# A change to a kernel

A Trainium2 kernel in raw Bass. Each change is traced through the code before it is run; then its result is given, and at the end why.

## The inputs

From the reference program:

~~~python
D_MODEL = 1024
BATCH = 1
SEQ = 256
DEPTH = 2
CTX_LEN = 256
GRID_W = 64
RMS_EPS = 1e-6
L2_EPS = 1e-6
ROPE_THETA = 10000.0
Q_BLOCK = 128
HEAD_DIM = 64
ATTN_SCALE = HEAD_DIM ** -0.5
DIFF_HEADS = 4
DIFF_V_DIM = 2 * HEAD_DIM
GQA_Q_HEADS = 8
GQA_KV_HEADS = 2
GQA_REP = GQA_Q_HEADS // GQA_KV_HEADS
DIFF_QK_W = DIFF_HEADS * 2 * HEAD_DIM
DIFF_V_W = DIFF_HEADS * DIFF_V_DIM
GQA_Q_W = GQA_Q_HEADS * HEAD_DIM
GQA_KV_W = GQA_KV_HEADS * HEAD_DIM
ATTN_SPLIT_IDX = (DIFF_QK_W, 2 * DIFF_QK_W, 2 * DIFF_QK_W + DIFF_V_W,
                  2 * DIFF_QK_W + DIFF_V_W + GQA_Q_W,
                  2 * DIFF_QK_W + DIFF_V_W + GQA_Q_W + GQA_KV_W)
ATTN_IN_W = 2 * DIFF_QK_W + DIFF_V_W + GQA_Q_W + 2 * GQA_KV_W
ATTN_OUT_W = DIFF_V_W + GQA_Q_W
GDN_HEADS = 8
GDN_HEAD_DIM = 128
GDN_W = GDN_HEADS * GDN_HEAD_DIM
GDN_CONV_K = 4
GDN_CONV_LEFT = 2
GDN_CHUNK = 64
GDN_IN_W = 4 * GDN_W + 4 * GDN_HEADS
FFN_HIDDEN = -(-8 * D_MODEL // (3 * 256)) * 256
~~~

The reference program's inputs, by name, type and shape:

~~~text
x: float32 [1, 256, 1024]
c: float32 [1, 1024]
ctx: float32 [1, 256, 1024]
c_ctx: float32 [1024]
ada_w: float32 [2, 1024, 6144]
ada_b: float32 [2, 6144]
norm_g: float32 [2, 4, 1024]
attn_w_in: float32 [1, 1024, 2304]
attn_w_out: float32 [1, 1024, 1024]
diff_lambda: float32 [1, 4, 64]
diff_subln_g: float32 [1, 128]
gqa_qk_g: float32 [1, 2, 64]
gdn_w_in: float32 [1, 1024, 4128]
gdn_conv_w: float32 [1, 4, 3072]
gdn_a_log: float32 [1, 2, 8]
gdn_dt_bias: float32 [1, 2, 8]
gdn_norm_g: float32 [1, 128]
gdn_w_out: float32 [1, 1024, 1024]
ffn_w_gate_up: float32 [2, 1024, 5632]
ffn_w_down: float32 [2, 2816, 1024]
~~~

## The kernel

This version passes the check below. Parts that the changes do not touch are left out, as marked.

~~~python
from contextlib import ExitStack
import numpy as np
import concourse.bass as bass
from concourse import mybir
F32 = mybir.dt.float32
F32R = mybir.dt.float32r
BF16 = mybir.dt.bfloat16
ALU = mybir.AluOpType
ACT = mybir.ActivationFunctionType
AXIS_X = mybir.AxisListType.X
P = 128
D = 1024
KT = D // P
# ... lines 14 to 85 left out
GDN_STEPS = ([("ab", 0)] + [("k", h) for h in range(GH)] + [("v", h) for h in range(GH)]
             + [(kind, h) for h in range(GH) for kind in "qz"])
WHOLE_AT = 1 + 2 * GH
CONV_TILES = [s for s in GDN_STEPS if s[0] in "kvq"]
CONV_CHANNEL = {"q": 0, "k": GH, "v": 2 * GH}
DOWN_PARTS = ((0, 8), (8, 16), (16, FT))
# ... lines 92 to 113 left out
def ada_after(phase, step):
    if phase == "start":
        return list(range(16))
    pair = lambda base, m: [base + 2 * m, base + 2 * m + 1]
    if phase == "qkv" and step % 2:
        return pair(16, step // 2)
    if phase == "att" and step in ADA_UNITS:
        return pair(34, ADA_UNITS.index(step))
    if phase == "gate0" and step in ADA_GATES:
        return pair(34 + 2 * len(ADA_UNITS), ADA_GATES.index(step))
    if phase in ADA_GAPS:
        a = ADA_GAPS[phase] + sum(GAP_COUNTS[:step])
        return list(range(a, a + GAP_COUNTS[step]))
    return []
# ... lines 128 to 134 left out
    first, last = ada_edges(n)
    before = [ada_batch(n) - 1] if first and ada_batch(n) > 1 else []
# ... lines 137 to 144 left out
    for layer in range(2):
# ... lines 146 to 155 left out
def backbone(nc, x, c, ctx, c_ctx, ada_w, ada_b, norm_g, attn_w_in, attn_w_out, diff_lambda,
             diff_subln_g, gqa_qk_g, gdn_w_in, gdn_conv_w, gdn_a_log, gdn_dt_bias, gdn_norm_g,
             gdn_w_out, ffn_w_gate_up, ffn_w_down, tables, out):
    with ExitStack() as stack:
# ... lines 160 to 164 left out
        def place(name, shape, dtype=F32):
# ... lines 166 to 169 left out
        N_RAW, N_SPLIT = 8, 3
        xT = place("xT", [KT, T])
        H_BASE = top[0]
        h_both = place("h_both", [2, KT, T], F32R)
        h_hi, h_lo = h_both[:, 0], h_both[:, 1]
        W_BASE = top[0]
        h_work = at("h_work", [KT, T], F32, H_BASE + KT * T * 4)
# ... lines 177 to 180 left out
        BIG = top[0]
# ... lines 182 to 191 left out
        gates = place("gates", [13, 4, 2 * GH])
# ... lines 193 to 207 left out
        ident, ones = tab[:, C_IDENT:C_IDENT + P], tab[:, C_ONES:C_ONES + P]
# ... lines 209 to 216 left out
        act_hi = at("act_hi", [FT, T], F32R, BIG)
        act_lo = at("act_lo", [FT, T], F32R, BIG + FT * T * 4)
# ... lines 219 to 272 left out
        pre_rstd, pre_sq, _ = norm_views("pre", BIG + 73728)
        post_views = [norm_views("post0", BIG + 73728), norm_views("post1", H_BASE + 16384),
                      norm_views("post2", BIG + 73728)]
        y_views = [at("y0", [KT, T], F32, BIG), at("y1", [KT, T], F32, H_BASE),
                   at("y2", [KT, T], F32, BIG)]
# ... lines 278 to 283 left out
        done_at = {}
        y_acc_parts, x_parts, scaled_parts = [sem("y_acc_ctx")], [sem("x_ctx_updated")], [sem("post_ctx_scaled")]
        sq_parts, pre_parts, h32_parts = [sem("pre_sq_ctx_ready")], [sem("pre_ctx_scaled")], [sem("h32_ctx_ready")]
        hi_parts, h_parts = [sem("h_hi_ctx_ready")], [sem("h_ctx_ready")]
# ... lines 288 to 296 left out
        rows_ready, mods_ready = sem("rows_ready"), sem("mods_ready")
# ... lines 298 to 300 left out
        y_acc_ready, x_updated = sem("y_acc_ready"), sem("x_updated")
# ... lines 302 to 327 left out
        if LAST_SUB < 2:
            chunks = [k for k in chunks if k[0] == "ada" or k[0] in ("qkv", "attout") or k[1] == 0]
        where = {key: n for n, key in enumerate(chunks)}
        split_chunks = [key for key in chunks if key[0] != "ada" and key[0] != "gdnout"
                        and not (key[0] == "gdn" and key[1] in "qz")]
# ... lines 333 to 338 stand in the diff
            j = (n - LATE) % (N_SPLIT + 1)
            if n in SPARE:
                slot = SPARE[n]
            elif n < LATE:
                slot = turns % N_SPLIT
# ... lines 344 to 353 left out
        def ahead(key, stop=None):
# ... lines 355 to 359 left out
        for n, key in enumerate(chunks):
# ... lines 361 to 365 left out
        def wait_product(eng, job):
            eng.wait_ge(products_done, done_at[job])
        def wait_evacuated(eng, job):
            bank, turn = turn_of[job]
            eng.wait_ge(evacuated[bank], turn)
        def release(ins, job):
            ins.then_inc(evacuated[turn_of[job][0]], 1)
        def bank(job):
            return banks[turn_of[job][0]]
        def chunk_shape(key):
            if key[0] == "down" and key[1] == 0:
                a, b = DOWN_PARTS[key[3]]
                return b - a, P
            return KT, 2 * 2 * GH if key[:2] == ("gdn", "ab") else P
        def mod_col(layer, part, k, s):
            return mods[:, layer, part, k, s:s + 1]
# ... lines 382 to 385 left out
        y_acc_parts.append(y_acc_ready)
        x_parts.append(x_updated)
        scaled_parts.append(post_scaled)
        sq_parts.append(pre_sq_ready)
        pre_parts.append(pre_scaled)
# ... lines 391 to 404 stand in the diff
            if i == 0:
                wait_evacuated(eng, ("x", k))
# ... lines 407 to 420 left out
        CONV_LEFT = 2
# ... lines 422 to 481 left out
        def core_jobs():
            jobs = [("T32", 0)]
# ... lines 484 to 494 left out
            jobs += scan_jobs(3, None, ("KS", "VN"))
            for hq in range(2):
                jobs += [("O", 3, d, hq) for d in range(2)] + [("read", 2 * hq + m) for m in range(2)]
            return jobs
        def gdn_tensor(pe, take, finish, project, project_together, project_whole, to_tokens, turn_rows):
# ... lines 500 to 510 stand in the diff
            def decays(bank_list):
                dsts = [take(("E",) + b, "extra") for b in bank_list]
                for i in range(4):
                    for (c, d, hq), dst in zip(bank_list, dsts):
# ... lines 515 to 528 left out
            FOUR = [(d, q) for q in range(2) for d in range(2)]
            def off_diagonal(half):
                jobs = [("Z32", d, half, q) for d, q in FOUR]
                dsts = [take(job, "extra") for job in jobs]
# ... lines 533 to 872 left out
        def gdn_vector(dve, link, split_to, take_mods):
# ... lines 874 to 1021 left out
            for job in core_jobs():
                kind = job[0]
                if kind == "T32":
                    half = job[1]
                    for d, q in [(d, q) for q in range(2) for d in range(2)]:
# ... lines 1027 to 1032 left out
                        if q == d:
# ... lines 1034 to 1036 left out
                            last = nc.vector.tensor_tensor(
# ... lines 1038 to 1048 left out
                elif kind == "KQ":
# ... lines 1050 to 1052 left out
                    for d in range(2):
                        decay = attn_of(c, d, hq)
                        last = nc.vector.tensor_tensor(decay, shaped_as(units(bank(job)), decay), decay, ALU.mult)
                    release(last, job)
                elif kind == "KS":
# ... lines 1058 to 1060 left out
                    for i in range(4):
                        h = 4 * hq + i
                        last = nc.vector.scalar_tensor_tensor(
# ... lines 1064 to 1066 left out
                elif kind == "S":
# ... lines 1068 to 1072 left out
                    else:
                        dve.wait_ge(state_decayed, decayed_at[s, d, hq])
                        ins = nc.vector.tensor_tensor(state[:, slots, :], units(bank(job)), state[:, slots, :], ALU.add)
                    release(ins, job)
                elif kind == "O":
# ... lines 1078 to 1082 left out
                    else:
                        wait_evacuated(dve, ("O", s - 1, 1 - d, hq))
                        ins = nc.vector.tensor_tensor(dst, dst, units(bank(job)), ALU.add)
# ... lines 1086 to 1173 left out
        def _(pe):
            jobs = [0]
            def finish(ins, job):
                jobs[0] += 1
                done_at[job] = jobs[0]
                ins.then_inc(products_done, 1)
            def take(job, ring="work"):
                b = RINGS[ring][taken[ring] % len(RINGS[ring])]
                taken[ring] += 1
                if used[b]:
                    pe.wait_ge(evacuated[b], used[b])
                used[b] += 1
                turn_of[job] = (b, used[b])
                return banks[b]
# ... lines 1188 to 1217 left out
            def three(dst, stationary, moving, kk, first, last, before=None):
                for k in kk:
                    if before:
                        before(k)
                    for a, b in ((0, 0), (0, 1), (1, 0)):
                        m = nc.tensor.matmul(dst, stationary(a, k), moving(b, k),
                                             start=(first and k == kk[0] and a == b == 0),
                                             stop=(last and k == kk[-1] and a == 1))
                return m
# ... lines 1227 to 1247 left out
            def weights(key):
                slot = weight_slots(key)
                return lambda part, k: slot[part][:, k, :]
# ... lines 1251 to 1259 left out
            def project_together(first_of, lo, keys, widths=(P, P), ring="work"):
                dsts = [take(key, ring)[0:width, lo:T] for key, width in zip(keys, widths)]
                ws = [weights(key) for key in keys]
                for k in range(KT):
                    pe.wait_ge(h_ready, first_of * KT + k + 1)
                    for key, dst, w, width in zip(keys, dsts, ws, widths):
                        for a, b in ((0, 0), (0, 1), (1, 0)):
                            m = nc.tensor.matmul(dst, w(a, k)[:, 0:width], (h_hi, h_lo)[b][:, k, lo:T],
                                                 start=(k == a == b == 0), stop=(k == KT - 1 and a == 1))
                        if k == KT - 1:
                            finish(m, key)
# ... lines 1271 to 1296 left out
            def to_tokens(job, src, ring="work"):
                width = src.shape[0]
# ... lines 1299 to 1303 left out
            def pre_norm(i):
                lo = first_token(i)
                dst = take(("pre", i), "side")
                for k in range(KT):
                    pe.wait_ge(pre_sq_ready, i * KT + k + 1)
                    m = nc.tensor.matmul(dst[:, lo:T], ones, pre_sq[:, k % 4, lo:T],
                                         start=(k == 0), stop=(k == KT - 1))
                    finish(m, ("pre_sq", i, k))
                done_at[("pre", i)] = jobs[0]
            def post_norm(i):
                lo = first_out(i)
                pe.wait_ge(y_acc_ready, (i + 1) * KT)
                dst = take(("post", i), "side")
                finish(nc.tensor.matmul(dst[:, lo:T], ones, post_views[i][2][:, lo:T],
                                        start=True, stop=True), ("post", i))
            def attention_out():
                def heads_there(k):
                    pe.wait_ge(o_hi_ready, k + 1)
# ... lines 1322 to 1369 stand in the diff
                together = [("gate", layer, n) for n in range(3 if layer else HELD)]
                if layer:
# ... lines 1372 to 1374 left out
                for n in range(1, 2 * FT):
# ... lines 1376 to 1381 left out
                    ada(ada_after(f"gate{layer}", n))
                    if layer and n in LATE_AT:
                        turn_late(TURNED_LATE[3 + LATE_AT.index(n)])
# ... lines 1385 to 1391 stand in the diff
                        def hidden_there(k):
                            pe.wait_ge(act_hi_ready, k + 1)
                            pe.wait_ge(act_lo_ready, k + 1)
                        last = three(dst, lambda p, k: w(p, k - a), lambda p, k: (act_hi, act_lo)[p][:, k, :],
# ... lines 1396 to 1401 stand in the diff
                    pe.wait_ge(diag_ready, 1)
                    m = nc.tensor.matmul(dst, ones, gate_diag[:, 4 * job[1]:4 * job[1] + 4, :], start=True, stop=True)
# ... lines 1404 to 1410 left out
            def down_by_token():
                for half in range(2):
                    dsts = [take(("z", half, t)) for t in range(LAT // P)]
                    def add(t, k, w, a, b):
                        return nc.tensor.matmul(dsts[t], (late_hi, late_lo)[a][:, k, t * P:(t + 1) * P], w[b][:, k % 2, :],
                                                start=(k == a == b == 0), stop=(k == FT - 1 and a == 1))
# ... lines 1417 to 1513 left out
            for n in range(len(ATT_UNITS) + TURN_LAG + 2):
# ... lines 1515 to 1521 left out
                if n in SUBLN_AT:
                    h = SUBLN_AT.index(n)
                    wait_evacuated(pe, ("o", h))
                    finish(nc.tensor.matmul(take(("o_stat", h)), ones, o_sq, start=True, stop=True),
# ... lines 1526 to 1537 stand in the diff
                pre_norm(3)
                for job in TURNED_LATE[:3]:
# ... lines 1540 to 1542 left out
        def _(act):
# ... lines 1544 to 1549 left out
            def split_to(n):
                while splits[0] <= n:
                    m = splits[0]
                    key = split_chunks[m]
                    if hi_before(m) is not None:
                        wait_product(act, split_job(split_chunks[hi_before(m)]))
                    wait_raw(act, key)
                    tiles, w = chunk_shape(key)
                    nc.scalar.activation(w_hi[hi_slot(m)][:, 0:tiles, 0:w], raw_slot(key)[:, 0:tiles, 0:w],
                                         ACT.Copy).then_inc(w_hi_ready, 1)
                    splits[0] += 1
            def preload_logs():
                nc.scalar.preload_act_table_set("natural_log_exp_and_others")
            def rstd(dst, src, job, scale):
                wait_product(act, job)
                link(nc.scalar.activation(dst, src, ACT.Ln, bias=eps, scale=scale))
                release(nc.scalar.activation(dst, dst, ACT.Exp, scale=-0.5), job)
            def pre_norm(i):
                lo = first_token(i)
                layer, part = i // 2, 3 * (i % 2)
                for k in range(KT):
                    x_ready(act, i, k)
                    if k >= 4:
                        wait_product(act, ("pre_sq", i, k - 4))
                    nc.scalar.activation(pre_sq[:, k % 4, lo:T], xT[:, k, lo:T],
                                         ACT.Square).then_inc(pre_sq_ready, 1)
# ... lines 1576 to 1579 left out
                act.wait_ge(mods_ready, layer * 4 + (3 if part else 1))
                for k in range(KT + 1):
                    if k < KT:
                        act.wait_ge(pre_scaled, i * KT + k + 1)
                        for s in range(lo // CTX, 2):
                            a, b = STREAMS[s]
                            last = nc.scalar.activation(h_work[:, k, a:b], h_work[:, k, a:b],
                                                        ACT.Identity, scale=mod_col(layer, part + 1, k, s),
                                                        bias=mod_col(layer, part, k, s))
                        last.then_inc(h32_ready, 1)
                    for m in {0: [0], 1: []}.get(k, [k - 1]):
                        act.wait_ge(h32_ready, i * KT + m + 1)
# ... lines 1592 to 1667 stand in the diff
                wait_product(act, ("y", i, m))
                if m >= 2:
                    act.wait_ge(y_acc_ready, i * KT + m - 1)
                src = bank(("y", i, m))
                if m == 0:
                    act.wait_ge(mods_ready, i // 2 * 4 + (4 if i % 2 else 2))
                nc.scalar.activation(post_views[i][1][:, m % 2, lo:T], src[:, lo:T], ACT.Square)
                for s in range(lo // CTX, 2):
                    a, b = STREAMS[s]
                    last = nc.scalar.activation(y_views[i][:, m, a:b], src[:, a:b], ACT.Copy,
                                                scale=mod_col(i // 2, 3 * (i % 2) + 2, m, s))
                release(last, ("y", i, m))
            def post_norm(i):
                lo = first_out(i)
                rstd(post_views[i][0][:, lo:T], bank(("post", i))[:, lo:T], ("post", i), 1.0 / D)
# ... lines 1683 to 1686 left out
            def ffn(layer):
                i = 2 * layer + 1
                lo = first_token(i)
                for n in range(2 * FT):
# ... lines 1691 to 1693 left out
                    if layer:
# ... lines 1695 to 1699 left out
                        if n % 2:
# ... lines 1701 to 1704 left out
                            nc.scalar.activation(late_hi[:, n // 2, :], a_tmp[:, j % 2, lo:T],
                                                 ACT.Copy).then_inc(act_hi_ready, 1)
# ... lines 1707 to 1717 left out
                    else:
                        wait_evacuated(act, key)
                        nc.scalar.activation(act_hi[:, n // 2, lo:T], a_tmp[:, j % 2, lo:T],
                                             ACT.Copy).then_inc(act_hi_ready, 1)
                preload_logs()
                if layer:
                    square_by_token()
# ... lines 1725 to 1731 stand in the diff
                    if c < FT // 2 - 1:
                        continue
                    for t in range(LAT // P):
# ... lines 1735 to 1737 left out
                        if half:
                            act.wait_ge(y_bias, 1)
                            act.wait_ge(y_squared, 3 + t)
                            link(nc.scalar.activation(y_scale[:, t:t + 1], y_sums[:, 1, t:t + 1], ACT.Ln,
                                                      bias=y_rest[:, t:t + 1], scale=1.0 / D))
                            nc.scalar.activation(y_scale[:, t:t + 1], y_scale[:, t:t + 1], ACT.Exp,
                                                 scale=-0.5).then_inc(y_rstd, 1)
# ... lines 1745 to 1791 left out
            for n in range(len(ATT_UNITS) + TURN_LAG + 2):
                if n < len(ATT_UNITS):
                    tile, qb = ATT_UNITS[n]
                    for m in range(2):
# ... lines 1796 to 1799 left out
                        release(nc.scalar.activation(probs[:, n % PROB_RING, m, 0:keys_of(qb)],
                                                     bank(("s", n, m))[:, 0:keys_of(qb)], ACT.Exp,
                                                     bias=stats[:, n % 4, m:m + 1],
                                                     accum_out=stats[:, n % 4, 2 + m:3 + m]), ("s", n, m))
                if TURN_LAG < n <= len(ATT_UNITS) + TURN_LAG and ATT_UNITS[n - TURN_LAG - 1][1] == 3:
                    tile = ATT_UNITS[n - TURN_LAG - 1][0]
                    src = bank(("o", tile))
# ... lines 1807 to 1824 left out
                if n in SUBLN_AT:
                    h = SUBLN_AT.index(n)
                    rstd(o_sq, bank(("o_stat", h)), ("o_stat", h), 1.0 / P)
                if n >= SPLIT_OUT_AT:
# ... lines 1829 to 1837 stand in the diff
                pre_norm(3)
                ffn(1)
        @block.vector
        def _(dve):
# ... lines 1842 to 1847 left out
            def split_to(n):
                while splits[0] <= n:
                    m = splits[0]
                    key = split_chunks[m]
                    tiles, w = chunk_shape(key)
                    dve.wait_ge(w_hi_ready, m + 1)
                    nc.vector.tensor_tensor(w_lo[where[key] % N_RAW][:, 0:tiles, 0:w], raw_slot(key)[:, 0:tiles, 0:w],
                                            w_hi[hi_slot(m)][:, 0:tiles, 0:w].bitcast(F32),
                                            ALU.subtract).then_inc(w_lo_ready, 1)
                    splits[0] += 1
# ... lines 1858 to 1875 left out
            def ada(ids):
                for n in ids:
                    before, after = ada_turns(n)
                    for batch in before:
                        take_mods(batch)
                    if ada_edges(n)[1]:
                        rows_out(n)
                    for batch in after:
                        take_mods(batch)
# ... lines 1885 to 1893 left out
            def pre_norm(i):
                lo = first_token(i)
                split_to(split_no[FIRST_CHUNK[i]] + 1)
                wait_evacuated(dve, ("pre", i))
                for k in range(KT + AHEAD):
                    if k < KT and i:
                        scale_x(i, k)
                    if k >= AHEAD:
                        m = k - AHEAD
                        dve.wait_ge(h_hi_ready, i * KT + m + 1)
                        nc.vector.tensor_tensor(h_lo[:, m, lo:T], h_work[:, m, lo:T],
# ... lines 1905 to 1967 stand in the diff
                acc, sq = post_views[i][2][:, lo:T], post_views[i][1][:, m % 2, lo:T]
                wait_evacuated(dve, ("y", i, m))
                if m == 0:
                    nc.vector.tensor_copy(acc, sq).then_inc(y_acc_ready, 1)
                else:
                    dve.wait_ge(y_acc_ready, i * KT + m)
                    nc.vector.tensor_tensor(acc, acc, sq, ALU.add).then_inc(y_acc_ready, 1)
            def post_norm(i):
                lo = first_out(i)
                wait_evacuated(dve, ("post", i))
                for k in range(KT + 1):
                    if k < KT:
                        nc.vector.tensor_tensor(y_views[i][:, k, lo:T], y_views[i][:, k, lo:T],
                                                post_views[i][0][:, lo:T], ALU.mult).then_inc(post_scaled, 1)
                    if k:
                        dve.wait_ge(post_scaled, i * KT + k)
                        nc.vector.tensor_tensor(xT[:, k - 1, lo:T], y_views[i][:, k - 1, lo:T], xT[:, k - 1, lo:T],
                                                ALU.add).then_inc(x_updated, 1)
            def ffn(layer):
                i = 2 * layer + 1
                lo = first_token(i)
                for n in range(2 * FT):
# ... lines 1990 to 2010 left out
                    ada(ada_after(f"gate{layer}", n))
                if layer:
                    finish_by_token()
# ... lines 2014 to 2020 stand in the diff
                    split_to(ahead(("down", 1, half, c)))
# ... lines 2022 to 2028 left out
                    if half == 0:
                        nc.vector.tensor_scalar(y_rest, y_sums[:, 0, :], 1.0 / D, RMS_EPS, ALU.mult,
                                                ALU.add).then_inc(y_bias, 1)
                dve.wait_ge(y_gated_ready, 4)
                for t, half in TOKENS:
                    wait_evacuated(dve, ("xt", t, half))
                    dve.wait_ge(y_rstd, t + 1)
                    nc.vector.scalar_tensor_tensor(out=rows(out_sb[:, t], half), in0=rows(y_gated[:, t], half),
                                                   scalar=y_scale[:, t:t + 1], in1=rows(x_tok[:, t], half),
                                                   op0=ALU.mult, op1=ALU.add).then_inc(out_ready, 1)
# ... lines 2039 to 2118 left out
            for n in range(len(ATT_UNITS) + TURN_LAG + 2):
# ... lines 2120 to 2135 left out
                    split_o(h)
                if n >= SPLIT_OUT_AT:
# ... lines 2138 to 2146 stand in the diff
                    split_out(split_to, 2, m)
                    sum_y(2, m)
                post_norm(2)
                pre_norm(3)
# ... lines 2151 to 2201 left out
        def _(sp):
# ... lines 2203 to 2230 left out
            for n, key in enumerate(chunks):
# ... lines 2232 to 2249 left out
                elif key[0] == "attout":
# ... lines 2251 to 2253 left out
                    for g in range(GQA_KV):
                        src = rest[g * (KT - DIFF_HEADS) * HEAD:(g + 1) * (KT - DIFF_HEADS) * HEAD, :]
                        sp.dma_start(slot[g * HEAD:(g + 1) * HEAD, DIFF_HEADS:KT, :],
                                     src.rearrange("(r d) m -> d r m", d=HEAD)).then_inc(done, 16)
                else:
                    src = source(key)
                    dst = slot.rearrange("p (t a) m -> p t (a m)", t=2) if key[0] == "ada" or key[:2] == ("down", 1) else slot
                    sp.dma_start(dst[:, 0:src.shape[1], 0:src.shape[2]], src).then_inc(done, 16)
# ... lines 2262 to 2264 left out
                sp.dma_start(out[0, t * P:(t + 1) * P, cols], out_sb[:, t, cols]).then_inc(out_stored, 16)
            sp.wait_ge(out_stored, 16 * len(TOKENS))
# ... lines 2267 to 2272 stand in the diff
AHEAD = 3
LATE_AT, COPIED_AT = (10, 12, 14), (4, 5, 6, 12, 14, 16)
# ... lines 2275 to 2279 left out
    if key[0] in ("ada", "gate", "down", "qkv", "gdn"):
# ... lines 2281 to 2300 left out
~~~

## The check

Each version is built for the chip and then run in the instruction-level simulator with its race detector on. The run must end, and the outputs must be finite and agree with the reference within bounds. A version can fail by a data race, a semaphore race, a deadlock, NaN or inf, wrong values, a read of memory that it has not written, or a refusal by the build. The simulator fills memory that was never written with NaN and refuses most reads of bytes that still belong to an earlier tile.

## Change 1, to the kernel above

~~~diff
--- before.py
+++ after.py
@@ -333,6 +333,7 @@
         split_no = {key: n for n, key in enumerate(split_chunks)}
         LATE = split_no[("gate", 1, 0)]
         SPARE = {split_no["attout", m]: N_SPLIT + 1 + m - 3 for m in range(3, KT)}
+        SPARE.update({split_no["gdn", "k", n]: N_SPLIT - 1 + n for n in range(2, 4)})
         SPARE.update({split_no["gate", 0, n]: N_SPLIT + 1 + n - 3 for n in range(3, HELD + 2)})
         hi_slots, hi_users, last_user, turns = [], [], {}, 0
         for n in range(len(split_chunks)):
@@ -391,14 +392,16 @@
         h32_parts.append(h32_ready)
         hi_parts.append(h_hi_ready)
         h_parts.append(h_ready)
-        def part_no(i, k, s):
-            return k + 1 + (i * KT if s else 0)
-        def y_job(m, s):
-            return ("y" if s else "yc", 0, m)
-        def post_job(s):
-            return ("post" if s else "postc", 0)
-        def pre_job(s):
-            return ("pre" if s else "prec", 1)
+        def norm_no(j, k, s):
+            return (j if s else j - 1) * KT + k + 1
+        def acc_no(i, m, s):
+            return i * KT + m + 1 if s or i == 0 else KT + 1
+        def y_job(i, m, s):
+            return ("y" if s else "yc", i, m)
+        def post_job(i, s):
+            return ("post" if s else "postc", i)
+        def pre_job(j, s):
+            return ("pre" if s else "prec", j)
         def token_cols(s):
             return slice(*STREAMS[s])
         def x_ready(eng, i, k):
@@ -500,11 +503,9 @@
             def step(n):
                 kind, h = GDN_STEPS[n]
                 key = ("gdn", kind, h)
-                if n == 0:
-                    project_together(2, 0, [("gdn",) + GDN_STEPS[m] for m in range(2)], (chunk_shape(key)[1], P), "gdn")
-                elif n >= WHOLE_AT:
+                if n >= WHOLE_AT:
                     project_whole(key)
-                elif n > 1:
+                elif n >= DELTA_HELD:
                     project(key, key, 0, "gdn")
             def pick(g, row):
                 return ident[32 * g:32 * g + 32, 32 * g + row:32 * g + row + 1].to_broadcast([BLOCK, P])
@@ -1322,48 +1323,86 @@
                     pe.wait_ge(o_lo_ready, k + 1)
                 for s in range(2):
                     for m in range(KT):
-                        w = weights(("attout", m))
-                        finish(three(take(y_job(m, s))[:, token_cols(s)], w, lambda part, k: (h_hi, h_lo)[part][:, k, token_cols(s)],
-                                     range(KT), True, True, before=heads_there if m == s == 0 else None), y_job(m, s))
+                        w, job = weights(("attout", m)), y_job(0, m, s)
+                        finish(three(take(job)[:, token_cols(s)], w,
+                                     lambda part, k: (h_hi, h_lo)[part][:, k, token_cols(s)],
+                                     range(KT), True, True, before=heads_there if m == s == 0 else None), job)
                         if s and m == 0:
-                            post_part(0)
+                            post_part(0, 0)
                         if s and m == 4:
-                            pre_part(0)
-            def post_part(s):
-                pe.wait_ge(y_acc_parts[s], KT)
-                dst = take(post_job(s), "side")
-                finish(nc.tensor.matmul(dst[:, token_cols(s)], ones, post_views[0][2][:, token_cols(s)],
-                                        start=True, stop=True), post_job(s))
-            def pre_part(s):
-                dst = take(pre_job(s), "side")
+                            pre_part(1, 0)
+            def post_part(i, s):
+                pe.wait_ge(y_acc_parts[s], acc_no(i, KT - 1, s))
+                dst = take(post_job(i, s), "side")
+                finish(nc.tensor.matmul(dst[:, token_cols(s)], ones, post_views[i][2][:, token_cols(s)],
+                                        start=True, stop=True), post_job(i, s))
+            def pre_step(j, s, k):
+                if k == 0:
+                    take(pre_job(j, s), "side")
+                pe.wait_ge(sq_parts[s], norm_no(j, k, s))
+                m = nc.tensor.matmul(bank(pre_job(j, s))[:, token_cols(s)], ones, pre_sq[:, k % 4, token_cols(s)],
+                                     start=(k == 0), stop=(k == KT - 1))
+                finish(m, ("held_sq", j, s, k))
+                done_at[pre_job(j, s)] = jobs[0]
+            def pre_part(j, s):
                 for k in range(KT):
-                    pe.wait_ge(sq_parts[s], part_no(1, k, s))
-                    m = nc.tensor.matmul(dst[:, token_cols(s)], ones, pre_sq[:, k % 4, token_cols(s)],
-                                         start=(k == 0), stop=(k == KT - 1))
-                    finish(m, ("held_sq", s, k))
-                done_at[pre_job(s)] = jobs[0]
+                    pre_step(j, s, k)
+            def held_step(j, dsts, ws, s, k):
+                pe.wait_ge(h_parts[s], norm_no(j, k, s))
+                for key in dsts:
+                    width = dsts[key].shape[0]
+                    for a, b in ((0, 0), (0, 1), (1, 0)):
+                        m = nc.tensor.matmul(dsts[key][:, token_cols(s)], ws[key](a, k)[:, 0:width],
+                                             (h_hi, h_lo)[b][:, k, token_cols(s)],
+                                             start=(k == a == b == 0), stop=(k == KT - 1 and a == 1))
+                    if s and k == KT - 1:
+                        finish(m, key)
             def gates_held():
                 held = [("gate", 0, n) for n in range(HELD)]
                 dsts, ws = {}, {}
-                def add(keys, s, k):
-                    pe.wait_ge(h_parts[s], part_no(1, k, s))
-                    for key in keys:
-                        for a, b in ((0, 0), (0, 1), (1, 0)):
-                            m = nc.tensor.matmul(dsts[key][:, token_cols(s)], ws[key](a, k), (h_hi, h_lo)[b][:, k, token_cols(s)],
-                                                 start=(k == a == b == 0), stop=(k == KT - 1 and a == 1))
-                        if s and k == KT - 1:
-                            finish(m, key)
                 for keys in [held[0:2]] + [[key] for key in held[2:]]:
                     for key in keys:
                         dsts[key], ws[key] = take(key), weights(key)
                     for k in range(KT):
-                        add(keys, 0, k)
+                        held_step(1, {key: dsts[key] for key in keys}, ws, 0, k)
                         if keys[0] == held[0] and k == 1:
-                            post_part(1)
+                            post_part(0, 1)
                     if keys[0] == held[HELD - 2]:
-                        pre_part(1)
+                        pre_part(1, 1)
                 for k in range(KT):
-                    add(held, 1, k)
+                    held_step(1, dsts, ws, 1, k)
+            def delta_held():
+                held = [("gdn",) + GDN_STEPS[n] for n in range(DELTA_HELD)]
+                dsts = {key: take(key, "gdn")[0:chunk_shape(key)[1]] for key in held}
+                ws = {key: weights(key) for key in held}
+                for k in range(KT):
+                    held_step(2, dsts, ws, 0, k)
+                    if k >= 2:
+                        pre_step(2, 1, k - 2)
+                for k in range(KT - 2, KT):
+                    pre_step(2, 1, k)
+                for k in range(KT):
+                    held_step(2, dsts, ws, 1, k)
+            def last_down():
+                m = KT - 1
+                keys = [("down", 0, m, part) for part in range(len(DOWN_PARTS))]
+                ws = [weights(key) for key in keys]
+                for s in range(2):
+                    job = y_job(1, m, s)
+                    dst = take(job)[:, token_cols(s)]
+                    for part, (a, b) in enumerate(DOWN_PARTS):
+                        last = three(dst, lambda p, k: ws[part](p, k - a),
+                                     lambda p, k: (act_hi, act_lo)[p][:, k, token_cols(s)],
+                                     range(a, b), part == 0, part == len(DOWN_PARTS) - 1)
+                        finish(last, keys[part] if s else ("downc", m, part))
+                        if s and part == 0:
+                            post_part(1, 0)
+                    done_at[job] = jobs[0]
+                ada(ada_after("gap1", 0))
+                post_part(1, 1)
+                ada(ada_after("gap1", 1))
+                pre_part(2, 0)
+                ada(ada_after("gap1", 2))
             def ffn(layer):
                 i = 2 * layer + 1
                 lo = first_token(i)
@@ -1385,7 +1424,7 @@
                 if layer:
                     down_by_token()
                     return
-                for m in range(KT):
+                for m in range(KT - 1):
                     dst = take(("y", i, m))
                     for part, (a, b) in enumerate(DOWN_PARTS):
                         w = weights(("down", layer, m, part))
@@ -1396,6 +1435,7 @@
                                      range(a, b), part == 0, part == 2, before=hidden_there if m == 0 else None)
                         finish(last, ("down", layer, m, part))
                     done_at[("y", i, m)] = jobs[0]
+                last_down()
             def turn_late(job):
                 dst = take(job, "late")
                 if job[0] == "row":
@@ -1526,12 +1566,8 @@
                            ("o_stat", h))
             attention_out()
             ffn(0)
-            ada(ada_after("gap1", 0))
-            post_norm(1)
             if LAST_SUB == 3:
-                ada(ada_after("gap1", 1))
-                pre_norm(2)
-                ada(ada_after("gap1", 2))
+                delta_held()
                 gdn_tensor(pe, take, finish, project, project_together, project_whole, to_tokens, turn_rows)
                 project_gdn_out()
                 post_norm(2)
@@ -1592,76 +1628,106 @@
                         nc.scalar.activation(h_hi[:, m, lo:T], h_work[:, m, lo:T], ACT.Copy).then_inc(h_hi_ready, 1)
                     if k == KT - 3:
                         split_to(ahead(FIRST_CHUNK[i]))
-            def take_part(m, s):
-                wait_product(act, y_job(m, s))
+            def take_part(i, m, s):
+                job = y_job(i, m, s)
+                wait_product(act, job)
                 if m >= 2:
-                    act.wait_ge(y_acc_parts[s], m - 1)
-                src = bank(y_job(m, s))[:, token_cols(s)]
+                    if i == 0:
+                        act.wait_ge(y_acc_parts[s], m - 1)
+                    else:
+                        act.wait_ge(y_acc_ready, acc_no(i, m - 2, 1))
+                src = bank(job)[:, token_cols(s)]
                 if m == 0:
                     act.wait_ge(mods_ready, 2)
-                nc.scalar.activation(post_views[0][1][:, m % 2, token_cols(s)], src, ACT.Square)
-                release(nc.scalar.activation(y_views[0][:, m, token_cols(s)], src, ACT.Copy, scale=mod_col(0, 2, m, s)),
-                        y_job(m, s))
-            def post_part(s):
-                rstd(post_views[0][0][:, token_cols(s)], bank(post_job(s))[:, token_cols(s)], post_job(s), 1.0 / D)
-            def pre_part(s):
-                rstd(pre_rstd[:, token_cols(s)], bank(pre_job(s))[:, token_cols(s)], pre_job(s), 1.0 / D)
-                act.wait_ge(mods_ready, 3)
-            def square_part(k, s):
-                act.wait_ge(x_parts[s], k + 1)
+                nc.scalar.activation(post_views[i][1][:, m % 2, token_cols(s)], src, ACT.Square)
+                release(nc.scalar.activation(y_views[i][:, m, token_cols(s)], src, ACT.Copy,
+                                             scale=mod_col(0, 3 * i + 2, m, s)), job)
+            def post_part(i, s):
+                rstd(post_views[i][0][:, token_cols(s)], bank(post_job(i, s))[:, token_cols(s)], post_job(i, s), 1.0 / D)
+            def pre_part(j, s):
+                rstd(pre_rstd[:, token_cols(s)], bank(pre_job(j, s))[:, token_cols(s)], pre_job(j, s), 1.0 / D)
+                act.wait_ge(mods_ready, 3 if j == 1 else 5)
+            def square_part(j, k, s):
+                act.wait_ge(x_parts[s], (j - 1) * KT + k + 1)
                 if k >= 4:
-                    wait_product(act, ("held_sq", s, k - 4))
+                    wait_product(act, ("held_sq", j, s, k - 4))
                 nc.scalar.activation(pre_sq[:, k % 4, token_cols(s)], xT[:, k, token_cols(s)],
                                      ACT.Square).then_inc(sq_parts[s], 1)
-            def modulate_part(k, s):
-                act.wait_ge(pre_parts[s], part_no(1, k, s))
+            def modulate_part(j, k, s):
+                layer, part = j // 2, 3 * (j % 2)
+                act.wait_ge(pre_parts[s], norm_no(j, k, s))
                 nc.scalar.activation(h_work[:, k, token_cols(s)], h_work[:, k, token_cols(s)], ACT.Identity,
-                                     scale=mod_col(0, 4, k, s), bias=mod_col(0, 3, k, s)).then_inc(h32_parts[s], 1)
-            def round_part(k, s):
-                act.wait_ge(h32_parts[s], part_no(1, k, s))
-                nc.scalar.activation(h_hi[:, k, token_cols(s)], h_work[:, k, token_cols(s)], ACT.Copy).then_inc(hi_parts[s], 1)
-            def h_part(s, other):
+                                     scale=mod_col(layer, part + 1, k, s),
+                                     bias=mod_col(layer, part, k, s)).then_inc(h32_parts[s], 1)
+            def round_part(j, k, s):
+                act.wait_ge(h32_parts[s], norm_no(j, k, s))
+                nc.scalar.activation(h_hi[:, k, token_cols(s)], h_work[:, k, token_cols(s)],
+                                     ACT.Copy).then_inc(hi_parts[s], 1)
+            def h_part(j, s, other):
                 for k in range(KT + 1):
                     if k < KT:
-                        modulate_part(k, s)
+                        modulate_part(j, k, s)
                     if k:
-                        round_part(k - 1, s)
+                        round_part(j, k - 1, s)
                     other(k)
+            def down_held():
+                take_part(1, KT - 1, 0)
+                post_part(1, 0)
+                for k in range(KT):
+                    square_part(2, k, 0)
+                    if k == 3:
+                        take_part(1, KT - 1, 1)
+                    if k == 5:
+                        post_part(1, 1)
+                first = split_no["gdn", "ab", 0]
+                split_to(first + 1)
+                pre_part(2, 0)
+                def squares(k):
+                    if k < KT:
+                        square_part(2, k, 1)
+                    if k == 0:
+                        split_to(first + 2)
+                h_part(2, 0, squares)
+                pre_part(2, 1)
+                def steps(k):
+                    if k in (4, 7):
+                        split_to(first + DELTA_HELD + k // 7)
+                h_part(2, 1, steps)
             def out_held():
                 for m in range(KT):
                     split_out(split_to, 0, m)
-                    take_part(m, 0)
-                take_part(0, 1)
-                post_part(0)
-                take_part(1, 1)
+                    take_part(0, m, 0)
+                take_part(0, 0, 1)
+                post_part(0, 0)
+                take_part(0, 1, 1)
                 for k in range(3):
-                    square_part(k, 0)
-                take_part(2, 1)
+                    square_part(1, k, 0)
+                take_part(0, 2, 1)
                 for k in range(3, 4):
-                    square_part(k, 0)
+                    square_part(1, k, 0)
                 split_gate(split_to, 0)
-                take_part(3, 1)
-                take_part(4, 1)
+                take_part(0, 3, 1)
+                take_part(0, 4, 1)
                 for k in range(4, KT):
-                    square_part(k, 0)
+                    square_part(1, k, 0)
                 split_gate(split_to, 1)
-                pre_part(0)
+                pre_part(1, 0)
                 def other(k):
                     if k in (1, 4, 7):
-                        take_part(5 + k // 3, 1)
-                h_part(0, other)
+                        take_part(0, 5 + k // 3, 1)
+                h_part(1, 0, other)
                 split_gate(split_to, 2)
-                post_part(1)
+                post_part(0, 1)
                 split_gate(split_to, 3)
                 for k in range(KT):
-                    square_part(k, 1)
+                    square_part(1, k, 1)
                     if k == 3:
                         split_gate(split_to, 4)
-                pre_part(1)
+                pre_part(1, 1)
                 def gates(k):
                     if k == KT - 2:
                         split_gate(split_to, HELD)
-                h_part(1, gates)
+                h_part(1, 1, gates)
                 split_gate(split_to, HELD + 1)
             def take_y(i, m):
                 lo = first_out(i)
@@ -1725,7 +1791,9 @@
                     return
                 for m in range(KT):
                     split_to(ahead(("down", layer, m, 2), LAST_DOWN[layer]))
-                    take_y(i, m)
+                    if m < KT - 1:
+                        take_y(i, m)
+                down_held()
             def square_by_token():
                 for half, c in LAST_HALVES:
                     split_to(ahead(("down", 1, half, c)))
@@ -1829,9 +1897,7 @@
                     split_to(split_no["attout", 0] + n - SPLIT_OUT_AT)
             out_held()
             ffn(0)
-            post_norm(1)
             if LAST_SUB == 3:
-                pre_norm(2)
                 gdn_scalar(act, link, split_to, rstd, preload_logs)
                 out_project(2, "gdnout")
                 post_norm(2)
@@ -1905,63 +1971,96 @@
                                                 h_hi[:, m, lo:T].bitcast(F32), ALU.subtract).then_inc(h_ready, 1)
                         if m == KT - 4:
                             split_to(ahead(FIRST_CHUNK[i]))
-            def sum_part(m, s):
-                acc, sq = post_views[0][2][:, token_cols(s)], post_views[0][1][:, m % 2, token_cols(s)]
-                wait_evacuated(dve, y_job(m, s))
+            def sum_part(i, m, s):
+                acc, sq = post_views[i][2][:, token_cols(s)], post_views[i][1][:, m % 2, token_cols(s)]
+                wait_evacuated(dve, y_job(i, m, s))
                 if m == 0:
                     nc.vector.tensor_copy(acc, sq).then_inc(y_acc_parts[s], 1)
                 else:
-                    dve.wait_ge(y_acc_parts[s], m)
+                    if i == 0:
+                        dve.wait_ge(y_acc_parts[s], m)
+                    else:
+                        dve.wait_ge(y_acc_ready, acc_no(i, m - 1, 1))
                     nc.vector.tensor_tensor(acc, acc, sq, ALU.add).then_inc(y_acc_parts[s], 1)
-            def x_part(s, other):
-                wait_evacuated(dve, post_job(s))
+            def renorm(i, k, s):
+                nc.vector.tensor_tensor(y_views[i][:, k, token_cols(s)], y_views[i][:, k, token_cols(s)],
+                                        post_views[i][0][:, token_cols(s)], ALU.mult).then_inc(scaled_parts[s], 1)
+            def add_x(i, k, s):
+                dve.wait_ge(scaled_parts[s], i * KT + k + 1)
+                nc.vector.tensor_tensor(xT[:, k, token_cols(s)], y_views[i][:, k, token_cols(s)],
+                                        xT[:, k, token_cols(s)], ALU.add).then_inc(x_parts[s], 1)
+            def x_part(i, s, other):
+                wait_evacuated(dve, post_job(i, s))
                 for k in range(KT + 1):
                     if k < KT:
-                        nc.vector.tensor_tensor(y_views[0][:, k, token_cols(s)], y_views[0][:, k, token_cols(s)],
-                                                post_views[0][0][:, token_cols(s)], ALU.mult).then_inc(scaled_parts[s], 1)
+                        renorm(i, k, s)
                     if k:
-                        dve.wait_ge(scaled_parts[s], k)
-                        nc.vector.tensor_tensor(xT[:, k - 1, token_cols(s)], y_views[0][:, k - 1, token_cols(s)],
-                                                xT[:, k - 1, token_cols(s)], ALU.add).then_inc(x_parts[s], 1)
+                        add_x(i, k - 1, s)
                     other(k)
-            def h_part(s, other):
-                wait_evacuated(dve, pre_job(s))
+            def h_part(j, s, other):
+                wait_evacuated(dve, pre_job(j, s))
                 for k in range(KT + AHEAD):
                     if k < KT:
-                        nc.vector.tensor_tensor(h_work[:, k, token_cols(s)], xT[:, k, token_cols(s)], pre_rstd[:, token_cols(s)],
-                                                ALU.mult).then_inc(pre_parts[s], 1)
+                        nc.vector.tensor_tensor(h_work[:, k, token_cols(s)], xT[:, k, token_cols(s)],
+                                                pre_rstd[:, token_cols(s)], ALU.mult).then_inc(pre_parts[s], 1)
                     if k >= AHEAD:
                         m = k - AHEAD
-                        dve.wait_ge(hi_parts[s], part_no(1, m, s))
+                        dve.wait_ge(hi_parts[s], norm_no(j, m, s))
                         nc.vector.tensor_tensor(h_lo[:, m, token_cols(s)], h_work[:, m, token_cols(s)],
-                                                h_hi[:, m, token_cols(s)].bitcast(F32), ALU.subtract).then_inc(h_parts[s], 1)
+                                                h_hi[:, m, token_cols(s)].bitcast(F32),
+                                                ALU.subtract).then_inc(h_parts[s], 1)
                     other(k)
+            def down_held():
+                sum_part(1, KT - 1, 0)
+                def last_sum(k):
+                    if k == 4:
+                        sum_part(1, KT - 1, 1)
+                x_part(1, 0, last_sum)
+                wait_evacuated(dve, post_job(1, 1))
+                for k in range(4):
+                    renorm(1, k, 1)
+                    if k:
+                        add_x(1, k - 1, 1)
+                first = split_no["gdn", "ab", 0]
+                split_to(first + 1)
+                def updates(k):
+                    if k < 4:
+                        renorm(1, k + 4, 1)
+                    if k < 5:
+                        add_x(1, k + 3, 1)
+                    if k == 1:
+                        split_to(first + 2)
+                h_part(2, 0, updates)
+                def steps(k):
+                    if k in (6, 9):
+                        split_to(first + DELTA_HELD + k // 9)
+                h_part(2, 1, steps)
             def out_held():
                 for m in range(KT):
                     split_out(split_to, 0, m)
-                    sum_part(m, 0)
-                sum_part(0, 1)
+                    sum_part(0, m, 0)
+                sum_part(0, 0, 1)
                 def sums(k):
                     if k in (2, 5):
-                        sum_part(1 + k // 3, 1)
-                x_part(0, sums)
+                        sum_part(0, 1 + k // 3, 1)
+                x_part(0, 0, sums)
                 split_gate(split_to, 0)
-                sum_part(3, 1)
-                sum_part(4, 1)
+                sum_part(0, 3, 1)
+                sum_part(0, 4, 1)
                 split_gate(split_to, 1)
                 def more_sums(k):
                     if k in (3, 6, 9):
-                        sum_part(4 + k // 3, 1)
-                h_part(0, more_sums)
+                        sum_part(0, 4 + k // 3, 1)
+                h_part(1, 0, more_sums)
                 split_gate(split_to, 2)
                 def gates(k):
                     if k in (3, 6):
                         split_gate(split_to, 2 + k // 3)
-                x_part(1, gates)
+                x_part(0, 1, gates)
                 def last_gates(k):
                     if k == KT:
                         split_gate(split_to, HELD)
-                h_part(1, last_gates)
+                h_part(1, 1, last_gates)
                 split_gate(split_to, HELD + 1)
             def sum_y(i, m):
                 lo = first_out(i)
@@ -2014,7 +2113,9 @@
                     return
                 for m in range(KT):
                     split_to(ahead(("down", layer, m, 2), LAST_DOWN[layer]))
-                    sum_y(i, m)
+                    if m < KT - 1:
+                        sum_y(i, m)
+                down_held()
             def finish_by_token():
                 rows = lambda ap, half: ap[:, half * 512:(half + 1) * 512]
                 for half, c in LAST_HALVES:
@@ -2138,9 +2239,7 @@
                     split_to(split_no["attout", 0] + n - SPLIT_OUT_AT)
             out_held()
             ffn(0)
-            post_norm(1)
             if LAST_SUB == 3:
-                pre_norm(2)
                 ada([ADA_N - 1])
                 gdn_vector(dve, link, split_to, take_mods)
                 for m in range(KT):
@@ -2267,6 +2366,7 @@
 ROW_DMAS = 12
 EARLY_SCALES = 6
 HELD = 5
+DELTA_HELD = 3
 LATE_TABLES_AT = 19
 TURNED_SLOT, Z64_SLOT, Q_DEC_SLOT, Z_SLOT = 0, 2, 5, 7
 LAST_SUB = 3
~~~

### Trace

**Step 1, inventory.**
- `SPARE.update(... "gdn","k",n ...)`: w_hi slots 4 and 5 for k2 and k3.
- Helper names: `norm_no`, `acc_no`, `y_job`, `post_job`, `pre_job` take an index.
- `step(n)`: steps 0 to 2 no longer project.
- PE: `post_part`, `pre_step`, `held_step` generalised; new `delta_held` ("gdn" banks, "side" bank) and `last_down` (two work banks, two post banks, one pre bank).
- PE `ffn`: loop to KT-1, then `last_down`; main drops `post_norm(1)`, `pre_norm(2)` and the gap1 calls.
- ACT and DVE: part helpers take an index; new `down_held`; old norm calls dropped.
- `DELTA_HELD = 3`.

**Step 2, indices of the old uses.** For j=1, `norm_no` gives k+1 for context and 8+k+1 for latent, as `part_no(1,k,s)` did. For i=0, `acc_no(0,7,s)` is 8, the old `KT`. `mod_col(0, 3*i+2)` is part 2 for i=0 and the modulate parts 4 and 3 come back for j=1. Layer 0's attention output keeps its numbers.

**Step 3, y_acc counts.** `y_acc_ctx` holds 8 after layer 0's attention output, and `sum_part(1,7,0)` makes 9; `acc_no(1,7,0)` is KT+1 = 9. `y_acc_ready` holds 8, `sum_y(1,0..6)` makes 15, and `sum_part(1,7,1)` makes 16 = `acc_no(1,7,1)`. ACT's reuse of the sq slot waits for `acc_no(1,5,1)` = 14, the sum of m=5, the earlier user of slot 1. DVE's add waits for 15, the sum of m=6. Sub-layer 2 later asks 24, which 16+8 meets.

**Step 4, the other counts.** `scaled_parts` and `x_parts` reach 16 each for both streams. `add_x(1,k,s)` waits 8+k+1 and `square_part(2,k,s)` waits 8+k+1. For j=2, `norm_no` is 8+k+1 on the context semaphores and 16+k+1 on the latent ones, which start at 8 and 16. `pre_norm(3)` starts from 24 and finds it. No count is off.

**Step 5, does `last_down` close a cycle?** PE: context product, latent part 0, `post_part(1,0)` waiting 9, parts 1 and 2, gap ada, `post_part(1,1)` waiting 16, ada, `pre_part(2,0)`. ACT: `take_part(1,7,0)` needs only the context product, whose `done_at[job]` is set before latent work. DVE then makes 9. ACT `post_part(1,0)`, then squares 0 to 3 need x_ctx 12. DVE's `x_part(1,0)` at k=4 does `add_x(1,3,0)`, giving 12, before `last_sum` waits for ACT's `take_part(1,7,1)` at square 3. That order holds.

**Step 6, squares 4 and 5 before ACT's `post_part(1,1)`.** `square_part(2,4,0)` waits `("held_sq",2,0,0)`, made by `pre_part(2,0)`, which PE reaches after only issuing the post matmul. PE does `take(pre_job(2,0),"side")` while ("post",1) is unevacuated, since ACT reads it at k==5. With two side banks the pre job gets the bank of ("postc",1), already released. With one bank it would deadlock: `take` waits for ACT, and ACT waits for held_sq. RINGS is left out, so this stays open as a risk; the old order never required two.

**Step 7, `split_to` against `last_down`.** At m=7 ACT runs `split_to(ahead(("down",0,7,2), LAST_DOWN[layer]))`. The three parts take the three rotating slots, each freed by a product of down m=6. A split past the last down would wait on latent parts 1 or 2, behind `post_part(1,0)`; the stop value is left out. The printed `split_to(first + 1)` in `down_held` comes after `post_part(1,1)`, where those parts are finished, since `finish(last, keys[part] if s ...)` registers the real keys.

**Step 8, aliased bytes.** T is 512 and a tile row is 2048 bytes. y1 covers h_hi, and post1 starts at H_BASE+16384, which is h_work and h_lo tile 0. Does `h_part(2,0)` overwrite latent statistics still in use? It touches `h_work[:,k,token_cols(0)]`, the low 1024 bytes of each tile, while `renorm(1,k,1)` reads latent columns, the high 1024, if `norm_views` packs whole T rows (left out, but every size visible is a multiple of T). Context y1 is dead once `x_part(1,0)` ends, ahead of DVE's h_work writes that ACT's h_hi waits on. Latent h_work is written only in `h_part(2,1)`, after `updates` has done renorm 7 (k=3) and add_x 7 (k=4).

**Step 9, pre views against act_lo.** FT is 22, so act_lo lies at BIG+45056 to 90112 and the pre views at BIG+73728 begin at its tile 14. Squares of the context write context columns while PE still reads latent columns of act_lo. The context reads ended before `post_part(1,0)`, on whose chain x_ctx 9 depends. Latent squares follow `take_part(1,7,1)`, hence all latent products. Disjoint or ordered.

**Step 10, `delta_held`.** Three banks stay open. Each context pass starts with `start=(k == a == b == 0)`; the latent start clears the bits of the whole bank, but the context sums in that bank are complete and their data stay, as the Trainium skill's PSUM page says that only bits are cleared. Widths: ab uses 32 partitions and `ws[key](a,k)[:,0:32]`; k0 and k1 use 128. Three banks in "gdn" and a side bank outside them are required; their sizes are not printed.

**Step 11, its progress.** PE needs the splits of ab, k0 and k1. ACT splits k1 in `squares(0)`, DVE at `updates(1)`, neither behind PE's h products. ACT's latent square k≥4 waits `held_sq(2,1,k-4)`, which PE issues after `held_step` of k-2. That needs h_lo[k-2], from DVE trip k+1, waiting on round k-2, done at ACT trip k-1. DVE's `add_x(1,k,1)` is at trip k-3. The last trips: `pre_step(2,1,6)` and 7 follow held step 7, and ACT `pre_part(2,1)` follows. It advances.

**Step 12, k2 and k3 weights.** All three rotating slots belong to held weights, so splitting first+3 and first+4 at ACT trips 4 and 7 needs other slots: N_SPLIT-1+2 = 4 and 5. Indices first+3 and first+4 are k2 and k3 in `GDN_STEPS`. DVE's trips 6 and 9 come after ACT's trips 4 and 7, which need of DVE only h_work 4 and 7. `hi_before` waits on the slot's former user. Whether slots 4 and 5 share bytes with delta-net buffers is not visible.

**Step 13, removed work.** DVE's `ada([ADA_N - 1])` still follows the norm, and ACT's `mods_ready` 5 equals the old 1*4+1. ACT's wait for the layer 0 FFN gate remains in `take_y(1,0)`. Both engines' operands are of kinds already in use.

**Step 14, weighing.** Every printed count, column split and wait chain closes. What remains is unseen, among it the number of "side" and "gdn" banks (a deadlock if too few) and the spare slots' place (a race). The riskiest new access is the context h_work write over the post1 views, closed by `token_cols(s)` with `wait_evacuated(dve, post_job(1, 1))`. The forecast is a pass, with deadlock as the leading alternative.

Verdict before the run: it passes the check (chance of passing: 70 in 100).

### Result

The version passed the check. It also gave the right result on a Trainium2 chip.

## Why change 1 passed

A near version deadlocked:

~~~text
DeadlockException: Deadlock detected!
simulate(): machine quiescent with 55 timeline(s) still parked — deadlock:
  core 0 I-11140: parked on SemWait { wait: SyncWait { sync_type: semaphore, id: 106, ant_name: Some("h_hi_ctx_ready"), wait_mode: sem_ge_imm, wait_value: Some(13), wait_reg: None }, receive_overhead_ns: 7 }
  core 0 I-12315: parked on SemWait { wait: SyncWait { sync_type: semaphore, id: 109, ant_name: Some("evacuated0"), wait_mode: sem_ge_imm, wait_value: Some(6), wait_reg: None }, receive_overhead_ns: 8 }
[cut]
~~~

From that version to this one:

~~~diff
--- before.py
+++ after.py
@@ -1337,12 +1337,15 @@
                 finish(nc.tensor.matmul(dst[:, token_cols(s)], ones, post_views[i][2][:, token_cols(s)],
                                         start=True, stop=True), post_job(i, s))
+            def pre_step(j, s, k):
+                if k == 0:
+                    take(pre_job(j, s), "side")
+                pe.wait_ge(sq_parts[s], norm_no(j, k, s))
+                m = nc.tensor.matmul(bank(pre_job(j, s))[:, token_cols(s)], ones, pre_sq[:, k % 4, token_cols(s)],
+                                     start=(k == 0), stop=(k == KT - 1))
+                finish(m, ("held_sq", j, s, k))
+                done_at[pre_job(j, s)] = jobs[0]
             def pre_part(j, s):
-                dst = take(pre_job(j, s), "side")
                 for k in range(KT):
-                    pe.wait_ge(sq_parts[s], norm_no(j, k, s))
-                    m = nc.tensor.matmul(dst[:, token_cols(s)], ones, pre_sq[:, k % 4, token_cols(s)],
-                                         start=(k == 0), stop=(k == KT - 1))
-                    finish(m, ("held_sq", j, s, k))
-                done_at[pre_job(j, s)] = jobs[0]
+                    pre_step(j, s, k)
             def held_step(j, dsts, ws, s, k):
                 pe.wait_ge(h_parts[s], norm_no(j, k, s))
@@ -1375,6 +1378,8 @@
                 for k in range(KT):
                     held_step(2, dsts, ws, 0, k)
-                    if k == 5:
-                        pre_part(2, 1)
+                    if k >= 2:
+                        pre_step(2, 1, k - 2)
+                for k in range(KT - 2, KT):
+                    pre_step(2, 1, k)
                 for k in range(KT):
                     held_step(2, dsts, ws, 1, k)
~~~

The riskiest place is the loop through PE, ACT and DVE while the context products run and latent squares are taken. ACT calls `square_part(2, k, 1)` inside `h_part(2, 0, squares)`, and from k=4 it waits for `("held_sq", j, s, k - 4)`, because `pre_sq` is indexed by `k % 4`. The near version ran `pre_part(2, 1)` only after context `held_step` k=5. That step needs `h_lo[5]`, hence `round_part` 5, which is in ACT's trip 6. ACT already stands in trip 4 at square 4, with rounds 0 to 3 done, so `h_hi_ctx_ready` is 8+4 = 12. DVE's next wait is `norm_no(2, 4, 0)` = 13, as the message prints for I-11140; that this is DVE's wait follows from the code. The cut message does not tie I-12315 to a line.

The present lines `if k >= 2:` and `pre_step(2, 1, k - 2)` remove the cycle. Square k needs pre step k-4, issued after `held_step` k-2, which needs round k-2, made in ACT's trip k-1. Square 4 needs round 2 from trip 3; square 7 needs round 5 from trip 6. The deciding rule comes from the code: each engine's in-order waits must not require its own later work.

The trace in hindsight. Step 11 decided it: "PE issues after held_step of k-2" is the very margin the near version lacked, and its trip numbers recount correctly. Two sentences are too wide, without harm to the verdict. Step 5 says that `take_part(1,7,0)` needs only the context product, but it also waits for `y_acc_ready` 14, as step 3 says, and that comes from DVE's earlier `sum_y(1,5)`. Step 7 says that a split past the last down would wait on latent parts 1 or 2; by `slot = turns % N_SPLIT`, if `turns` counts each such split, the first one past it would wait for its slot only on latent part 0, ahead of `post_part(1,0)`. Steps 6, 7, 8, 10 and 12 rested on left-out lines: the "side" and "gdn" rings, the stop value in `LAST_DOWN`, the packing in `norm_views`, and the bytes of slots 4 and 5. The simulator run settles that none of these deadlocks or races under the check. Step 6's one-bank case therefore does not arise, although the ring's size stays unprinted. The chip's right result is separate evidence for that run. Step 14 left deadlock open because of bank counts; the near version's deadlock came instead from the order that step 11 had closed.

To carry over. When one engine's loop interleaves two streams through a small ring such as `pre_sq[:, k % 4, ...]`, find for each reuse wait the consumer's place in its own queue, and check that everything ahead of it there needs only earlier trips of the waiting loop.
